# A change to a kernel

A Trainium2 kernel in raw Bass. Each change is traced through the code before it is run; then its result is given, and at the end why.

## The inputs

From the reference program:

~~~python
D_MODEL = 1024
BATCH = 1
SEQ = 256
DEPTH = 2
HEAD_DIM = 64
A_HEADS = D_MODEL // 256
B_HEADS = D_MODEL // 256
C_HEADS = D_MODEL // 128
A_WIDTH = A_HEADS * HEAD_DIM
B_WIDTH = B_HEADS * HEAD_DIM
C_WIDTH = C_HEADS * HEAD_DIM
D_MIX = A_WIDTH + B_WIDTH + C_WIDTH
CHUNK = 128
LN_EPS = 1e-5
RW_DECAY_LORA = 64
RW_A_LORA = 64
RW_GATE_LORA = 128
GN_EPS = 64e-5
C_KV_GROUPS = 2
C_Q_PER_GROUP = C_HEADS // C_KV_GROUPS
C_KV_WIDTH = C_KV_GROUPS * HEAD_DIM
CMP_BLOCK = 32
CMP_STRIDE = 16
CMP_HIDDEN = 2 * HEAD_DIM
SLC_BLOCK = 64
SLC_TOPK = 16
WINDOW = 512
Q_BLOCK = 128
NEG_INF = -1e30
FORCE = 1e4
ROPE_THETA = 500000.0
ROPE_DIM = HEAD_DIM // 4
D_FF = 2816
N_EXPERTS = 8
TOP_K = 2
PLE_DIM = 256
RMS_EPS = 1e-6
N_DENSE = (DEPTH + 1) // 2
N_MOE = DEPTH // 2
A_SIZES = (A_WIDTH, A_WIDTH)
B_SIZES = (B_WIDTH, B_WIDTH, B_WIDTH, RW_DECAY_LORA, RW_A_LORA, RW_GATE_LORA)
C_SIZES = (C_WIDTH,) + (C_KV_WIDTH,) * 6 + (3 * C_HEADS,)
A_COLS = 2 * A_WIDTH
N_MIXERS = 4
def setup_inputs(seed=0):
    out = dict(first_inputs(seed))
    for name, value in second_inputs(seed + 1).items():
        if name != "x":
            out[name + "_2"] = value
    return out
def setup_inputs(seed=0):
    import zlib
    import numpy as np
    out = dict(_drawn_inputs(seed))
    spreads = {}
    factors = {'router_b': 2.801,
     'ada_b_2': 3.617,
     'fox_fb_2': 28.376,
     'pool_scale_2': 3.31,
     'ret_gn_g_2': 3.85,
     'conv_b_2': 8.0,
     'conv_ln_g_2': 3.672,
     'conv_ln_b_2': 42.986}
    for name, (base, spread) in spreads.items():
        noise = np.random.default_rng([zlib.crc32(name.encode()), seed]).standard_normal(out[name].shape)
        drawn = base * np.exp(spread * noise) if base else spread * noise
        out[name] = __import__('jax').numpy.asarray(drawn.astype(out[name].dtype))
    for name, factor in factors.items():
        out[name] = (out[name] * factor).astype(out[name].dtype)
    return out
~~~

## The kernel

This version passes the check below. Parts that the changes do not touch are left out, as marked.

~~~python
import contextlib
import math
import numpy as np
import concourse.bass as bass
from concourse import mybir
from concourse.mybir import EngineType
F32 = mybir.dt.float32
I32 = mybir.dt.int32
ALU = mybir.AluOpType
ACT = mybir.ActivationFunctionType
AXX = mybir.AxisListType.X
WORKERS = (EngineType.PE, EngineType.Activation, EngineType.DVE)
P = 128
SEQ, D = 256, 1024
NT = SEQ // P
KD = D // P
HD = 64
# ... lines 18 to 20 left out
SLOT = 3072
ADA_TILES = 16
NSLOT = 11
NWALK = 4
COLS = SLOT // KD
# ... lines 26 to 31 left out
TILES1 = -(-DIN1 // COLS)
TILES2 = -(-DIN2 // COLS)
# ... lines 34 to 40 left out
class Queue:
# ... lines 42 to 45 left out
        self.count, self.met, self.before, self.key = {}, {}, None, f"start_{self.name}"
        self.ins, self.unsignalled = None, False
    def part(self, stage):
        self.close()
        self.key = f"{stage}_{self.name}"
# ... lines 51 to 55 left out
    def wait_ge(self, *signals):
        self.close()
        if not self.book.counting:
            for s in signals:
                self.until(*self.book.value[s])
# ... lines 61 to 63 left out
    def __call__(self, op, *args, **kw):
        self.close()
        if self.ordered and self.before is not None:
# ... lines 67 to 70 left out
    def then_inc(self, signal):
        assert self.unsignalled
        self.unsignalled = False
        n = self.count[self.key] = self.count.get(self.key, 0) + 1
        if not self.book.counting:
            self.ins.then_inc(self.book.sem(self.key), 1)
            assert signal is None or self.book.value[signal] == (self.key, n), signal
        elif signal is not None:
            assert signal not in self.book.value, signal
            self.book.value[signal] = (self.key, n)
        self.before = (self.key, n)
    def load(self, dst, src, into, signal):
        self.close()
        key = f"landed_{into}"
        n = self.count[key] = self.count.get(key, 0) + 16
        if self.book.counting:
            self.book.value[signal] = (key, n)
        else:
            self.q.dma_start(dst, src).then_inc(self.book.sem(key), 16)
    def apart(self):
        self.close()
        self.met, self.before = {}, None
class Carve:
    def __init__(self, mem, at=0):
        self.mem, self.at, self.size = mem, at, mem.shape[1]
    def __call__(self, *dims):
        n = math.prod(dims)
        ap = self.mem[:, self.at:self.at + n]
        self.at += n
        assert self.at <= self.size, (self.at, self.size)
        if len(dims) == 2:
            ap = ap.rearrange("p (a b) -> p a b", a=dims[0])
        elif len(dims) == 3:
            ap = ap.rearrange("p (a b c) -> p a b c", a=dims[0], b=dims[1])
        elif len(dims) == 4:
            ap = ap.rearrange("p (a b c d) -> p a b c d", a=dims[0], b=dims[1], c=dims[2])
        return ap
def spread(ap, axis, n):
    ap = ap.unsqueeze(axis)
    shape = list(ap.shape)
    shape[axis] = n
    return ap.to_broadcast(shape)
def fields(table, at=0):
    out = {}
    for name, width in table:
        out[name] = (at, width)
        at += width
    return out, at
def const_arrays():
    s = np.arange(P)[:, None]
    t = np.arange(P)[None, :]
    f = np.float32
    both, one, two = {}, {}, {}
    both["ident"] = (s == t)
    both["tri"] = (s <= t)
# ... lines 126 to 131 stand in the diff
    both["inv1"] = np.broadcast_to((1.0 / (f(500000.0) ** (np.arange(0, 16, 2, dtype=f) / f(16)))).astype(f)[None], (P, 8))
    both["inv2"] = np.broadcast_to((f(10000.0) ** (-np.arange(32, dtype=f) / f(32))).astype(f)[None], (P, 32))
    same = (s // 64 == t // 64)
    one["tri64"] = (s <= t) & same
    one["shift"] = (t == s + 1)
    one["carry"] = (s == P - 1) & (t == 0)
    strict, incl = (s < t) & same, (s <= t) & same
    one["mask4"] = np.concatenate([strict, incl, strict, incl], 1)
    one["levels"] = np.concatenate(
        [((s // (2 * b) == t // (2 * b)) & (s % (2 * b) < b) & (t % (2 * b) >= b)) for b in (1, 2, 4, 8, 16, 32)], 1)
    one["half"] = (np.arange(P)[:, None] // 64 == np.arange(2)[None, :])
    tok = np.arange(P)[:, None, None] + P * np.arange(NT)[None, :, None]
    end = (np.arange(NCMP) * 16 + 31)[None, None, :]
    one["cmp01"] = (end <= tok).reshape(P, -1)
    one["cmpneg"] = np.where(end <= tok, 0.0, NEG).reshape(P, -1)
    sk = np.arange(SEQ)[:, None]
    tk = np.arange(SEQ)[None, :]
    band = []
    for w in POOLW:
        m = ((sk <= tk) & (sk > tk - w)) / np.minimum(tk + 1, w).astype(f) - (sk == tk)
        band += [m[:P], m[P:, P:]]
    two["band"] = np.concatenate(band, 1)
    decay = []
    for h in range(4):
        lg = math.log(1.0 - 2.0 ** (-5.0 - h))
        m = np.where(sk <= tk, np.exp(lg * np.maximum(tk - sk, 0)), 0.0) * HD ** -0.5
        decay += [m[:P], m[P:, P:]]
    two["decay"] = np.concatenate(decay, 1)
    return tuple({k: np.ascontiguousarray(v, dtype=f) for k, v in part.items()} for part in (both, one, two))
def const_places():
    both, one, two = const_arrays()
    places, shared = fields([(k, v.shape[1]) for k, v in both.items()])
# ... lines 164 to 169 left out
SMALL1 = [("kc_w2", 64), ("vc_w2", 64), ("pos", 16), ("lora", 512), ("g_up", 256), ("wst", 512), ("bs", 4)]
# ... lines 171 to 174 left out
def build(nc, d):
    V, S, T, G = nc.vector, nc.scalar, nc.tensor, nc.gpsimd
    book = Book(nc)
    pe, dve, act = Queue(book, T, "pe", False), Queue(book, V, "dve", True), Queue(book, S, "act", True)
    sp, pool = Queue(book, nc.sync, "sp", False), Queue(book, G, "pool", False)
# ... lines 180 to 182 left out
    places, shared_width, width1, width2 = const_places()
# ... lines 184 to 189 left out
    cst = sb("constants", max(width1, width2))
    stat = sb("stat", 64 + 4 * 48)
# ... lines 192 to 196 left out
    mods = sb("modulation", 2 * 48 + 16 + KD)
# ... lines 198 to 203 left out
    ps = nc.alloc_psum_tensor("ps", [P, 8, 512], F32)[:, :, :]
    cact, gains = mods[:, 112:112 + KD], mods[:, 96:112]
# ... lines 206 to 214 left out
    def C(name):
        at, n = places[name]
        return cst[:, at:at + n]
    def stats(n):
        return stat[:, 64 + 48 * n:112 + 48 * n]
# ... lines 220 to 239 left out
    def mm(out, stationary, moving, start=True, stop=True):
        return pe(T.matmul, out, stationary, moving, start=start, stop=stop)
    def turn(b, col, src):
        return pe(T.transpose, ps[:, b, col:col + P], src, C("ident"))
    def bank(b, **split):
        return ps[:, b, :].rearrange(f"p ({' '.join(split)} t) -> p {' '.join(split)} t", **split)
    HALVES, PLE_PARTS = ((0, 512), (512, 512)), ((0, COLS), (COLS, COLS), (2 * COLS, D - 2 * COLS))
    def act_squares(s, parts=HALVES, ready="{s}.h{i}{e}"):
        act.part("norm")
        act(S.activation, stat[:, 14:15], stat[:, 13:14], ACT.Sqrt)
        for i in range(NT):
            sums = stat[:, 16 + 4 * i:20 + 4 * i]
            for e, (at, n) in enumerate(parts):
                act.wait_ge(ready.format(s=s, i=i, e=e, n=2 * e + i))
                act(S.activation, xn[:, i, at:at + n], h[:, i, at:at + n], ACT.Square, scale=D ** -0.5,
                    accum_out=sums[:, e:e + 1])
                if e < len(parts) - 1:
                    act.then_inc(f"{s}.square{i}{e}")
            act.wait_ge(f"{s}.sum{i}")
            act(S.activation, stat[:, i:i + 1], sums[:, 0:1], ACT.Sqrt, bias=sums[:, len(parts) - 1:len(parts)]).then_inc(f"{s}.root{i}")
    def dve_sums(s, i, parts=HALVES):
        dve.part("norm")
        sums = stat[:, 16 + 4 * i:20 + 4 * i]
# ... lines 263 to 266 left out
    def dve_norm(s, parts=HALVES):
        for i in range(NT):
            dve_sums(s, i, parts)
            dve.wait_ge(f"{s}.root{i}")
            dve(V.reciprocal, stat[:, i:i + 1], stat[:, i:i + 1])
            dve(V.tensor_scalar, diag[:, i, :], C("ident"), stat[:, i:i + 1], None, ALU.mult).then_inc(f"{s}.diag{i}")
    def dve_natural(s):
        dve.part("norm")
        for i in range(NT):
            dve(V.tensor_scalar, xn[:, i, :], h[:, i, :], stat[:, i:i + 1], None, ALU.mult)
        dve.then_inc(f"{s}.natural")
    def pe_turn_h(s):
        pe.part("turn")
        for i in range(NT):
            pe.wait_ge(f"{s}.diag{i}")
            for q in range(2):
                for k in range(4):
                    mm(ps[:, 2 * i + q, k * P:(k + 1) * P], h[:, i, (4 * q + k) * P:(4 * q + k + 1) * P], diag[:, i, :])
                pe.then_inc(f"{s}.turned{i}{q}")
    def dve_scale_xt(s, mult):
        dve.part("turn")
        for i in range(NT):
            for q in range(2):
                dve.wait_ge(f"{s}.turned{i}{q}")
# ... lines 291 to 293 left out
    def dve_modulate_xt(s, mult, add):
        dve.part("turn")
        for i in range(NT):
            dve.wait_ge(f"{s}.turned{i}0")
# ... lines 298 to 301 left out
    def act_modulate_xt(s, mult, add):
        act.part("turn")
        act.wait_ge(f"{s}.modulation")
        for i in range(NT):
            act.wait_ge(f"{s}.turned{i}1")
# ... lines 307 to 312 left out
    def act_copy_xt(s):
        act.part("turn")
        for i in range(NT):
            for q in range(2):
                act.wait_ge(f"{s}.turned{i}{q}")
                act(S.copy, xt[:, 4 * q:4 * q + 4, i * P:(i + 1) * P], bank(2 * i + q, k=4))
            act.then_inc(f"{s}.xt{i}")
    def pe_win(s, t, i, where, width):
        pe.part("win")
        n = min(COLS, width - t * COLS)
# ... lines 323 to 333 left out
    def act_z(s, t, i, z, width):
        act.part("win")
        n = min(COLS, width - t * COLS)
        act.wait_ge(f"{s}.proj{t}{i}")
        act(S.copy, z[:, i, t * COLS:t * COLS + n], ps[:, (2 * t + i) % 2, 0:n]).then_inc(f"{s}.z{t}{i}")
    def pe_wout(s, turned, where):
        pe.part("wout")
        for c in range(3):
            w = slot(where[c])
            pe.wait_ge(f"{s}.wout{c}")
            for i in range(NT):
                if c == 0:
                    pe.wait_ge(f"{turned}.xt{i}")
# ... lines 347 to 360 left out
    def dve_head_norm(x, n, width, eps, tmp, st, s):
        s1_, s2_ = st[:, 0:n], st[:, 8:8 + n]
        dve(V.tensor_reduce, s1_, x, AXX, ALU.add)
# ... lines 364 to 366 left out
        dve(V.tensor_reduce, s2_, tmp, AXX, ALU.add)
# ... lines 368 to 394 left out
    def act_rope_sin(e):
        _, a, k, _ = rope_buffers(e)
        act.part("rope")
        act.wait_ge(f"rope.angle{e}")
        act(S.activation, (sin1, sin2)[e], a, ACT.Sin)
        act(S.activation, k, a, ACT.Abs).then_inc(f"rope.abs{e}")
    def dve_rope_turn(e):
# ... lines 402 to 404 left out
        dve(V.tensor_scalar, k, k, -1.0, math.pi / 2, ALU.mult, ALU.add).then_inc(f"rope.turned{e}")
    def act_rope_cos(e):
        _, _, k, _ = rope_buffers(e)
        act.part("rope")
        act.wait_ge(f"rope.turned{e}")
        act(S.activation, (cos1, cos2)[e], k, ACT.Sin).then_inc(f"rope.ready{e}")
# ... lines 411 to 421 left out
    def dve_softmax_shift(sc, heads, st, s):
        mx, n = st[:, 0:heads], sc.shape[2]
        dve(V.tensor_reduce, mx, sc, AXX, ALU.max)
# ... lines 425 to 428 left out
    def dve_softmax_sum(sc, heads, st, s):
        sm = st[:, 16:16 + heads]
        dve.wait_ge(f"{s}.exp")
        dve(V.tensor_reduce, sm, sc, AXX, ALU.add)
# ... lines 433 to 561 left out
        act(S.copy, at_kT, bank(6, a=2)).then_inc(f"at.kT{l}")
# ... lines 563 to 571 left out
    def pe_at_turn_pairs(l, i):
# ... lines 573 to 576 left out
        pe.then_inc(f"at.turned{l}{i}")
    def act_at_pairs(l, i):
        act.part("at")
        act.wait_ge(f"at.turned{l}{i}")
# ... lines 581 to 584 left out
    def dve_at_blocks(l):
        dve.part("at")
        dve.wait_ge(f"at.x2{l}1")
        for a in range(4):
            for hh in range(2):
                dve(V.tensor_tensor, at_blk[:, a, 8 * hh:8 * hh + 8, :],
                    at_x2[:, a, 16 * hh:16 * hh + 240].rearrange("p (n l b) -> p b l n", l=8, b=2)[:, 0],
                    spread(s1("pos")[:, 8 * hh:8 * hh + 8], 2, 15), ALU.add)
# ... lines 593 to 666 left out
        act(S.copy, at_pct, bank(6, a=4)).then_inc(f"at.pct{l}")
# ... lines 668 to 776 left out
        act(S.copy, rw_loT, bank(2, c=2)).then_inc(f"rw.loT{l}")
# ... lines 778 to 798 left out
    def dve_rw_keys(l):
# ... lines 800 to 804 left out
        dve(V.tensor_reduce, rw_ss, per_head(rw_tmp), AXX, ALU.add)
# ... lines 806 to 819 left out
    def pe_rw_cum(l):
# ... lines 821 to 828 left out
        pe.then_inc(f"rw.total{l}")
# ... lines 830 to 833 left out
    def act_rw_decays(l):
# ... lines 835 to 838 left out
        act(S.activation, rw_wn, cum, ACT.Exp, scale=-1.0)
        act(S.activation, rw_wi, cum, ACT.Exp).then_inc(f"rw.ewi{l}")
        act.wait_ge(f"rw.total{l}")
# ... lines 842 to 871 left out
        act(S.copy, dst, bank(b, a=2, i=NT)).then_inc(f"rw.{name}T{l}")
# ... lines 873 to 891 left out
    def dve_rw_first(l):
# ... lines 893 to 895 left out
        dve(V.tensor_tensor, rw_invT, spread(C("ident"), 1, 8), rw_lev, ALU.subtract).then_inc(f"rw.first{l}")
# ... lines 897 to 997 left out
        act(S.copy, rw_gT, bank(2, a=2)).then_inc(f"rw.gT{l}")
# ... lines 999 to 1019 left out
    def dve_rw_chunks(l):
# ... lines 1021 to 1025 left out
        for c in (1, 2):
            for lo_p in (0, 64):
                dve(V.tensor_tensor, rw_e[lo_p:lo_p + 64, c - 1],
                    ps[lo_p:lo_p + 64, 2 + c % 2, 0:128].rearrange("p (a d) -> p a d", a=2),
                    spread(C("ident")[lo_p:lo_p + 64, lo_p:lo_p + 64], 1, 2), ALU.add)
# ... lines 1031 to 1059 left out
                   rw_state[lo_p:lo_p + 64, c, hh // 2, :])
        pe.then_inc(f"rw.read{l}")
    def dve_rw_out(l):
        dve.part("rw")
        yv = rw_y.rearrange("p i (a b d) -> p i a b d", a=2, b=2)
        dve.wait_ge(f"rw.read{l}")
        for par in range(2):
            src = ps[:, 4 + par, 0:256].rearrange("p (i a d) -> p i a d", i=2, a=2)
            dve(V.tensor_tensor, yv[64:128, 0, :, par, :], yv[64:128, 0, :, par, :], src[64:128, 0], ALU.add)
            dve(V.tensor_tensor, yv[:, 1, :, par, :], yv[:, 1, :, par, :], src[:, 1], ALU.add)
        dve_head_norm(per_head(rw_y), 8, HD, 64e-5, per_head(rw_gnat), rw_st, f"rw{l}")
    def act_rw_norm_root(l):
        act.part("rw")
        act_root(rw_st[:, 8:16], 8, f"rw{l}")
    def dve_rw_bonus(l):
        dve.part("rw")
        dve(V.tensor_tensor, rw_gnat, rw_r, rw_k2, ALU.mult)
        dve(V.tensor_tensor, rw_gnat, rw_gnat, spread(r1("r_k"), 1, NT), ALU.mult)
        dve(V.tensor_reduce, rw_ss, per_head(rw_gnat), AXX, ALU.add)
        for i in range(NT):
            dve(V.tensor_tensor, rw_t2[:, i, :].rearrange("p (h d) -> p h d", h=4),
                rw_v[:, i, :].rearrange("p (h d) -> p h d", h=4), spread(rw_ss[:, 4 * i:4 * i + 4], 2, HD), ALU.mult)
    def dve_rw_finish(l):
        dve.part("rw")
        dve_head_scale(per_head(rw_y), 8, HD, rw_st, f"rw{l}")
        dve(V.tensor_tensor, rw_y, rw_y, spread(r1("gn_g"), 1, NT), ALU.mult)
        dve(V.tensor_tensor, rw_y, rw_y, spread(r1("gn_b"), 1, NT), ALU.add)
        dve(V.tensor_tensor, rw_y, rw_y, rw_t2, ALU.add)
        dve.wait_ge(f"rw.gg{l}")
        dve(V.tensor_tensor, xn[:, :, 256:512], rw_y, rw_gg, ALU.mult).then_inc(f"rw.out{l}")
    fw = Carve(zbuf)
    ff_silu, ff_hid = fw(2, SEQ), fw(2, SEQ)
# ... lines 1092 to 1098 stand in the diff
        if j > 1:
            pe.wait_ge(f"{s}.hid{j - 2}")
# ... lines 1101 to 1110 stand in the diff
        act.wait_ge(f"{s}.up{j}")
        if j > 1:
            act.wait_ge(f"{s}.hid{j - 2}")
        act(S.activation, ff_silu[:, j % 2, :], ps[:, j % 2, 0:SEQ], ACT.Silu).then_inc(f"{s}.silu{j}")
    def dve_ff_hid(s, j):
        dve.part("ff")
        dve.wait_ge(f"{s}.silu{j}")
        if j > 1:
            dve.wait_ge(f"{s}.down{j - 2}")
        dve(V.tensor_tensor, ff_hid[:, j % 2, :], ff_silu[:, j % 2, :], ps[:, 2 + j % 2, 0:SEQ], ALU.mult).then_inc(f"{s}.hid{j}")
    def pe_ff_down(s, j):
        w = slot(j % NSLOT)
        pe.part("ff")
        pe.wait_ge(f"{s}.hid{j}")
        for i in range(NT):
            for q in range(2):
                mm(ps[:, 4 + 2 * i + q, :], ff_hid[:, j % 2, i * P:(i + 1) * P], w[:, 2 * D + q * 512:2 * D + (q + 1) * 512],
                   j == 0, j == FB - 1)
                if j == FB - 1:
                    pe.then_inc(f"{s}.out{i}{q}")
        if j < FB - 1:
# ... lines 1132 to 1144 stand in the diff
        for j in range(FB):
            if j + 1 < FB:
                act_ff_silu(s, j + 1)
            if ada is not None and j < ADA_TILES:
                act_ada_load(s, ada, j)
    def act_ada_load(s, ada, n):
        if n == 0:
            act.wait_ge(*xt_ready(s, 1))
        if n > 1:
            act.wait_ge(f"{s}.adasum{n - 2}")
        for part in range(2):
            act.load(ada_half[n % 2][part], d["ada"][ada][n][:, part * HALF_W:(part + 1) * HALF_W], f"ada{n % 2}", f"{s}.ada{n}")
# ... lines 1157 to 1181 stand in the diff
        for j in range(FB):
            if j < NSLOT:
                sp.wait_ge(*slot_free[j])
            else:
                sp.wait_ge(f"{s}.down{j - NSLOT}")
            sp.load(slot(j % NSLOT), tiles[first + j], f"slot{j % NSLOT}", f"{s}.block{j}")
    NPIECE, RING_PIECES = FB // 2, 5
    PIECE_HOME = [1, 2, 3, 4, 0]
    pieces = ring.rearrange("p s n -> p (s n)")[:, 0:RING_PIECES * 2 * SLOT].rearrange("p (s n) -> p s n", s=RING_PIECES)
    LANES = [(0, 1, 2, 3, 4), (5, 6, 7)]
    def lane(x):
        return 0 if x in LANES[0] else 1
    def turn_in_lane(x):
        return LANES[lane(x)].index(x)
    def before(x):
        return LANES[lane(x)][turn_in_lane(x) - 1] if turn_in_lane(x) else None
    def after_in_lane(x):
        return LANES[lane(x)][turn_in_lane(x) + 1] if turn_in_lane(x) + 1 < len(LANES[lane(x)]) else None
    def piece(n):
        return pieces[:, PIECE_HOME[n % RING_PIECES], :]
    def piece_up(n, half, k, block, blocks):
        at = 2 * D * half + 2 * P * k + (block % 2) * P
        return piece(n)[:, at:at + blocks * P]
    def piece_down(n, block, q):
        at = 4 * D + (block % 2) * D + q * 512
        return piece(n)[:, at:at + 512]
    def wave_jobs(cap):
        if cap == P:
            return [[(0, P, 0, 2 * p, 2)] for p in range(NPIECE)]
        if cap == 64:
            waves = [[(64 * g, 64, 0, 4 * w + 2 * g, 2) for g in range(2)] for w in range(NPIECE // 2)]
            return waves + [[(64 * g, 64, 0, FB - 2 + g, 1) for g in range(2)]]
# ... lines 1214 to 1239 left out
    def aux_order():
        slots, done, waiting = {}, {}, []
        for x in range(1, NE):
            start = FIRST_WAVE[before(x)] if before(x) is not None else 0
            waiting += [(2 * FIRST_WAVE[x] - 1, 2 * start, ("gather", x, half), None) for half in range(2)]
        for x in range(NE):
            b = before(x)
            waiting += [(2 * LAST_WAVE[x] + 2, 2 * FIRST_WAVE[x] + 2, ("gates", x, i), None if b is None else ("scatter", b, 3))
# ... lines 1248 to 1250 left out
        for slot_ in range(2 * len(WAVES)):
            ready = [t for t in waiting if t[1] <= slot_ and (t[3] is None or t[3] in done)]
# ... lines 1253 to 1276 left out
    ro_sm = stat[:, 48:48 + NT]
    def expert_tokens(x, k):
        return mo_xg[lane(x)][:, turn_in_lane(x) % 2, k * CAP[x]:(k + 1) * CAP[x]]
    def pe_route():
# ... lines 1281 to 1290 left out
        mm(ps[:, 5, NE:2 * NE], C("ones"), ro_sel[:, 0, :], False, True)
        mm(ps[:, 5, 2 * NE:3 * NE], C("ones"), ro_sel[:, 0, :], True, False)
        mm(ps[:, 5, 2 * NE:3 * NE], C("ones"), ro_sel[:, 1, :], False, True)
# ... lines 1294 to 1296 left out
    def dve_beats(out, x, n):
# ... lines 1298 to 1301 left out
        dve(V.tensor_tensor, eq, eq, C("before").rearrange("p (e j) -> p e j", e=NE)[:, 0:n, 0:n], ALU.mult)
        dve(V.tensor_tensor, gt, gt, eq, ALU.add)
        dve(V.tensor_reduce, out, gt, AXX, ALU.add)
    def dve_route():
# ... lines 1306 to 1311 left out
        dve(V.tensor_reduce, ro_sm, ro_L, AXX, ALU.max)
# ... lines 1313 to 1317 left out
    def dve_order():
# ... lines 1319 to 1322 left out
        dve(V.tensor_reduce, ro_idx, ro_tmp, AXX, ALU.add)
        dve(V.tensor_scalar, order_i, ro_idx, float(NPIECE), None, ALU.mult).then_inc("route.order")
        for i in range(NT):
            dve(V.tensor_tensor, ro_tmp, ro_one, spread(ro_pv[:, i, :], 1, NE), ALU.mult)
            dve(V.tensor_reduce, ro_pos[:, :, i], ro_tmp, AXX, ALU.add)
# ... lines 1328 to 1330 left out
        dve(V.tensor_reduce, ro_idx, ro_tmp, AXX, ALU.add)
        dve(V.tensor_tensor, ro_idx, ro_idx, C("room"), ALU.add)
        dve(V.tensor_reduce, ro_sm[:, 0:1], ro_idx, AXX, ALU.max)
# ... lines 1334 to 1339 left out
        dve(V.tensor_reduce, ro_sm, ro_ex, AXX, ALU.add)
        dve(V.reciprocal, ro_sm, ro_sm)
        dve(V.tensor_tensor, ro_ex, ro_ex, spread(ro_sm, 2, NE), ALU.mult)
        for i in range(NT):
            dve(V.tensor_tensor, ro_tmp, ro_one, spread(ro_ex[:, i, :], 1, NE), ALU.mult)
            dve(V.tensor_reduce, ro_gate[:, :, i], ro_tmp, AXX, ALU.add)
# ... lines 1346 to 1350 left out
    def sp_moe():
# ... lines 1352 to 1357 left out
        def load(n, part, at, freed, value):
            x, p = PIECES[n]
            if n < RING_PIECES:
                sp.wait_ge(*free[2 * PIECE_HOME[n]], *free[2 * PIECE_HOME[n] + 1])
            else:
                sp.until(freed, value)
            src = d["moe"][p if book.counting else order[x] + p]
            sp.load(piece(n)[:, at], src[:, at], f"{part}{n % RING_PIECES}", f"moe.{part}{n}")
        for n in range(len(PIECES) + 1):
            if n < len(PIECES):
                load(n, "up", slice(0, 4 * D), "moe_waves", PIECE_WAVES[n - RING_PIECES] + 1)
            if n:
                load(n - 1, "down", slice(4 * D, 6 * D), "moe_freed", n - RING_PIECES)
# ... lines 1371 to 1411 left out
    def act_mo_gates(x, i):
# ... lines 1413 to 1415 left out
        if before(x) is not None:
# ... lines 1417 to 1463 left out
    def pe_mo_up(g):
        x, w, jobs = WAVES[g]
        pe.part("mo")
        for _, _, _, block, _ in jobs:
            pe.wait_ge(f"moe.up{PIECES.index((x, block // 2))}")
# ... lines 1469 to 1482 left out
        pe.then_inc(f"mo.up{g}")
    def act_mo_silu(g):
        rows, n = wave_shape(g)
        act.part("mo")
        act.wait_ge(f"mo.up{g}")
        if g > 1:
            act.wait_ge(f"mo.turned{g - 2}")
        act(S.activation, mo_hid[0:rows, g % 2, 0:n * P], ps[0:rows, g % 2, 0:n * P], ACT.Silu).then_inc(f"mo.silu{g}")
    def dve_mo_hid(g):
        rows, n = wave_shape(g)
        dve.part("mo")
        dve.wait_ge(f"mo.silu{g}")
        dve(V.tensor_tensor, mo_hid[0:rows, g % 2, 0:n * P], mo_hid[0:rows, g % 2, 0:n * P], ps[0:rows, g % 2, 2 * P:2 * P + n * P],
            ALU.mult).then_inc(f"mo.hid{g}")
    def pe_mo_turn(g):
# ... lines 1498 to 1501 left out
        for b in range(n):
            pe(T.transpose, ps[:, 6, b * P:b * P + rows], mo_hid[0:rows, g % 2, b * P:(b + 1) * P], C("ident")[0:rows, 0:rows])
        pe.then_inc(f"mo.turned{g}")
    def act_mo_turn(g):
        rows, n = wave_shape(g)
        act.part("mo")
        act.wait_ge(f"mo.turned{g}")
# ... lines 1509 to 1514 left out
    def pe_mo_down(n):
# ... lines 1516 to 1518 left out
        if p == 0 and before(x) is not None:
# ... lines 1520 to 1532 left out
    def act_mo_y(x):
        act.part("mo")
        act.wait_ge(f"mo.down{PIECES.index((x, NPIECE - 1))}")
        if before(x) is not None:
# ... lines 1537 to 1580 left out
    def pe_spread_gates():
        T.wait_ge(book.sem("all_rep"), 2)
        for n in range(4):
            i, e0 = divmod(n, 2)
            for e in range(4):
                t = T.matmul(ps[:, n, e * P:(e + 1) * P], al_rep[:, i, 4 * e0 + e, :], C("ident"), start=True, stop=True)
# ... lines 1587 to 1597 left out
    def pe_all_up(n):
        landed, value = book.value[f"moe.up{n // 2}"]
# ... lines 1600 to 1621 left out
    def act_all_silu(n):
# ... lines 1623 to 1625 left out
        S.activation(al_silu[:, n % 2, :], ps[:, n % 2, 0:SEQ], ACT.Silu).then_inc(book.sem("all_silu"), 1)
# ... lines 1627 to 1647 left out
    pl_sg = Carve(zbuf)(2, COLS)
    pl_pT = slot(PLE_UP_SLOT)[:, 2 * D:2 * D + 2 * SEQ].rearrange("p (k t) -> p k t", k=2)
    def ple_columns(n):
        c, i = divmod(n, 2)
        return c, i, c * COLS, min(COLS, D - c * COLS)
    def pe_ple(l):
# ... lines 1654 to 1656 left out
        for n in range(6):
# ... lines 1658 to 1671 left out
            pe.then_inc(f"{s}.up{n}")
# ... lines 1673 to 1681 left out
    def dve_ple(l):
        s = f"ple{l}"
        dve.part("ple")
        for n in range(6):
            _, i, at, width = ple_columns(n)
            dve.wait_ge(f"{s}.sig{n}", f"{s}.up{n}")
            dve(V.tensor_tensor, pl_sg[:, i, 0:width], pl_sg[:, i, 0:width], ps[:, 6 + n % 2, 0:width], ALU.mult).then_inc(f"{s}.mul{n}")
            dve(V.tensor_tensor, h[:, i, at:at + width], h[:, i, at:at + width], pl_sg[:, i, 0:width], ALU.add).then_inc(f"{s}.add{n}")
    def sp_ple(l, free):
        s = f"ple{l}"
        sp.wait_ge(*free[PLE_UP_SLOT])
        sp.load(slot(PLE_UP_SLOT)[:, 0:2 * D + 2 * SEQ], d["ple_proj"][l], f"slot{PLE_UP_SLOT}", f"{s}.up_w")
        for c in range(3):
            n = KD * min(COLS, D - c * COLS)
            sp.wait_ge(*free[PLEG[c]])
            sp.load(slot(PLEG[c])[:, 0:n], d["ple_gate"][l, c, :, 0:n], f"slot{PLEG[c]}", f"{s}.gate_w{c}")
    ad_rep = Carve(work, 16000)(16, P)
    def dve_adapt(l):
        dve.part("adapt")
        mod = mods[:, 48 * l:48 * l + 48]
        dve.wait_ge(f"small2{l}")
        dve(V.tensor_tensor, mod, mod, s2("ada_b"), ALU.add)
        for e, (at, name) in enumerate(((8, "g_mix"), (32, "g_ffn"))):
            o = gains[:, 8 * e:8 * e + 8]
            dve(V.tensor_scalar, o, mod[:, at:at + 8], 1.0, None, ALU.add)
            dve(V.tensor_tensor, o, o, s2(name), ALU.mult).then_inc(f"{('mixb', 'ffnb')[e]}{l}.modulation")
    def dve_adapt_gates(l):
        dve.part("adapt")
        mod = mods[:, 48 * l:48 * l + 48]
        for g, at in enumerate((16, 40)):
            dve(V.tensor_copy, ad_rep[:, 8 * g:8 * g + 8, :], spread(mod[:, at:at + 8], 2, P))
        dve.then_inc(f"adapt{l}.rep")
    def pe_adapt(l):
        pe.part("adapt")
        pe.wait_ge(f"adapt{l}.rep")
        for q in range(4):
            for e in range(4):
                mm(ps[:, 4 + q, e * P:(e + 1) * P], ad_rep[:, 4 * q + e, :], C("ident"))
# ... lines 1720 to 1737 left out
    def pe_cf_turn(l):
# ... lines 1739 to 1743 left out
        pe.then_inc(f"cf.turned{l}")
    def act_cf_turn(l):
        act.part("cf")
        act.wait_ge(f"cf.turned{l}", f"cf.pad{l}")
# ... lines 1748 to 1772 left out
        dve(V.tensor_copy, cf_y, bank(2, i=2)).then_inc(f"cf.y{l}")
# ... lines 1774 to 1782 left out
    def act_cf_out(l):
        act.part("cf")
        act.wait_ge(f"cf.normed{l}")
        act(S.activation, xn[:, :, 768:1024], cf_y, ACT.Silu).then_inc(f"cf.out{l}")
# ... lines 1787 to 1790 left out
    def pe_fx_turn(l, which):
# ... lines 1792 to 1797 left out
        pe.then_inc(f"fx.turned{l}{which}")
    def act_fx_turn(l, which):
        act.part("fx")
        act.wait_ge(f"fx.turned{l}{which}")
# ... lines 1802 to 1815 left out
        act(S.activation, fx_e1, fx_e1, ACT.Exp, scale=-1.0).then_inc(f"fx.exp{l}")
# ... lines 1817 to 1830 left out
    def pe_fx_sums(l):
# ... lines 1832 to 1835 left out
        mm(ps[:, 3, 4:8], C("ones"), fx_lf[:, 0, :], False, True)
        pe.then_inc(f"fx.cum{l}")
        for pair in range(2):
            pe.wait_ge(f"fx.kT{l}" if pair == 0 else f"fx.cq{l}")
            for e in range(2):
# ... lines 1841 to 1843 left out
                mm(ps[:, b, e * SEQ + P:(e + 1) * SEQ], fx_rep[:, hh, :], C("ones"), False, True)
# ... lines 1845 to 1914 left out
        act(S.copy, po_dT, bank(5, a=2)).then_inc(f"po.dT{l}")
# ... lines 1916 to 1943 left out
    def pe_re_turn(l, which):
# ... lines 1945 to 1949 left out
        pe.then_inc(f"re.turned{l}{which}")
    def act_re_turn(l, which):
        act.part("re")
        act.wait_ge(f"re.turned{l}{which}")
# ... lines 1954 to 1981 left out
        dve(V.tensor_copy, re_o, bank(6, i=2))
        dve_head_norm(per_head(re_o), 8, HD, 1e-6, per_head(re_t1), stats(1), f"re{l}")
    def act_re_gate(l):
        act.part("re")
        act.wait_ge(f"mixb{l}.z61", f"re.rotated{l}1")
        act(S.activation, re_gate, z2[:, :, 2308:2564], ACT.Silu).then_inc(f"re.gate{l}")
# ... lines 1988 to 1992 left out
        dve_head_scale(per_head(re_o), 8, HD, stats(1), f"re{l}")
        dve(V.tensor_tensor, re_o, re_o, spread(s2("gn_g"), 1, NT), ALU.mult)
        dve.wait_ge(f"re.gate{l}")
        dve(V.tensor_tensor, xn[:, :, 512:768], re_o, re_gate, ALU.mult).then_inc(f"re.out{l}")
    def pe_turn_mixed(s, outs):
        pe.part("turn")
        pe.wait_ge(*outs)
        for i in range(NT):
            for q in range(2):
                for k in range(4):
                    turn(2 * i + q, k * P, xn[:, i, (4 * q + k) * P:(4 * q + k + 1) * P])
                pe.then_inc(f"{s}.turned{i}{q}")
    def outs1(l):
        return f"ga.out{l}", f"rw.out{l}", f"at.out{l}11"
    def outs2(l):
        return f"cf.out{l}", f"fx.out{l}1", f"po.out{l}", f"re.out{l}"
    def dve_residual(s, after, which=None):
        dve.part("residual")
        for i in range(NT):
            for q in range(2):
                dve.wait_ge(f"{s}.out{i}{q}")
                if which is None:
                    dve_add_residual(i, q, ps[:, 4 + 2 * i + q, :])
                else:
                    dve_gated_add(which, i, q, ps[:, 4 + 2 * i + q, :])
                dve.then_inc(f"{after}.h{i}{q}")
    def pe_mixers1(l):
        s = f"mix{l}"
        def win(t, i):
            pe_win(s, t, i, WIN1, DIN1)
        pe_turn_h(s)
# ... lines 2024 to 2029 stand in the diff
        win(2, 1)
        win(3, 0)
        pe_rw_shift(l, 0, 1)
        pe_rw_shift(l, 1, 1)
        win(3, 1)
        win(4, 0)
        pe_rw_turn_lo(l)
        win(4, 1)
        pe_rw_lora(l)
        win(5, 0)
        win(5, 1)
        pe_ga_mix(l)
        pe_rw_cum(l)
        win(6, 0)
        pe_at_turn_q(l, 0, "raw")
        pe_at_turn_q(l, 1, "raw")
        for e in range(3):
            pe_rw_turn(l, e)
        win(6, 1)
        pe_rw_turn(l, 3)
        pe_at_turn_k(l)
        win(7, 0)
        for e in range(3):
            pe_rw_prod(l, e)
        win(7, 1)
        pe_at_turn_q(l, 0, "rot")
        pe_at_turn_q(l, 1, "rot")
        for e in range(3, 8):
            pe_rw_prod(l, e)
        pe_at_turn_pairs(l, 0)
        pe_at_turn_pairs(l, 1)
# ... lines 2061 to 2079 left out
        pe_at_values(l, 0, 0)
        pe_rw_xlx(l, 5)
        for e in range(4):
            pe_at_scores(l, 0, 1, e)
        pe_rw_hv(l)
        pe_at_weights(l, 0, 1, 0)
        pe_at_weights(l, 0, 1, 1)
        pe_rw_solve(l)
        pe_at_weights(l, 0, 1, 2)
        pe_at_weights(l, 0, 1, 3)
        pe_rw_inside(l)
        pe_at_values(l, 0, 1)
        pe_rw_turn_g(l)
        pe_at_scores(l, 1, 0, 0)
        pe_at_scores(l, 1, 0, 1)
        pe_rw_chunks(l)
        pe_at_weights(l, 1, 0, 0)
        pe_at_weights(l, 1, 0, 1)
        pe_rw_state(l, 1)
        pe_at_values(l, 1, 0)
        pe_rw_state(l, 2)
        for e in range(4):
            pe_at_scores(l, 1, 1, e)
        pe_rw_read(l)
        for c in range(4):
            pe_at_weights(l, 1, 1, c)
        pe_at_values(l, 1, 1)
        pe_turn_mixed(f"out{l}", outs1(l))
        pe_wout(s, f"out{l}", WOUT1)
        pe_turn_h(f"ffn{l}")
    def act_mixers1(l):
        s = f"mix{l}"
# ... lines 2112 to 2130 stand in the diff
        act_rw_lo_copy(l)
        z(4, 1)
        act_ga_root(l)
        z(5, 0)
        act_rw_wa(l)
        z(5, 1)
        act_rw_root(l)
        act_rw_decays(l)
        z(6, 0)
        act_at_q(l, 0, "raw")
        act_at_q(l, 1, "raw")
        for e in range(3):
            act_rw_turn(l, e)
        z(6, 1)
        act_rw_turn(l, 3)
        act_at_k(l)
        z(7, 0)
        z(7, 1)
        act_at_gates(l)
        act_at_q(l, 0, "rot")
        act_at_q(l, 1, "rot")
        act_at_pairs(l, 0)
        act_at_pairs(l, 1)
        act_rw_first(l)
        act_rw_lx(l, 1)
        act_at_hidden(l)
        act_at_compressed(l)
        act_rw_lx(l, 2)
        act_at_cmp_exp(l)
        act_rw_lx(l, 3)
        act_at_cmp_turn(l)
        act_rw_lx(l, 4)
        act_at_exp(l, 0, 0)
        act_at_weights(l, 0, 0, 0)
        act_at_weights(l, 0, 0, 1)
        act_rw_lx(l, 5)
        act_at_exp(l, 0, 1)
        for c in range(4):
            act_at_weights(l, 0, 1, c)
        act_rw_turn_g(l)
        act_at_exp(l, 1, 0)
        act_at_weights(l, 1, 0, 0)
        act_at_weights(l, 1, 0, 1)
        act_at_exp(l, 1, 1)
        for c in range(4):
            act_at_weights(l, 1, 1, c)
        act_rw_norm_root(l)
        act_copy_xt(f"out{l}")
        act_squares(f"ffn{l}")
# ... lines 2180 to 2192 stand in the diff
                dve_rope_turn(e)
        for c in range(2):
            for i in range(NT):
                dve_rw_mix(l, i, c)
        dve_ga_norm(l)
        dve_ga_affine(l)
        dve_rw_wa(l)
        dve_rw_keys(l)
        dve_rw_wx(l)
        dve_rw_keys2(l)
        dve_ga_out(l)
        dve_rw_factors(l)
        dve_at_rotate_q(l)
        dve_at_pairs(l)
        dve_at_rotate_k(l)
        for e in range(8):
            dve_rw_prod(l, e)
        dve_rw_first(l)
        dve_at_blocks(l)
        dve_rw_level(l, 1)
        dve_at_hidden(l)
        dve_rw_inverse(l, 1)
        dve_rw_level(l, 2)
        dve_at_cmp_mask(l)
        dve_rw_inverse(l, 2)
        dve_rw_level(l, 3)
        dve_at_cmp_weights(l)
        dve_rw_inverse(l, 3)
        dve_rw_level(l, 4)
        dve_at_cmp_out(l)
        for e in range(2):
            dve_at_mask(l, 0, 0, e)
# ... lines 2225 to 2234 left out
        dve_at_sum(l, 0, 1)
        dve_rw_solve(l)
        dve_rw_inside(l)
        dve_at_out(l, 0, 1)
        for e in range(2):
            dve_at_mask(l, 1, 0, e)
        dve_at_shift(l, 1, 0)
        dve_rw_chunks(l)
        dve_at_sum(l, 1, 0)
        dve_rw_state(l, 1)
        dve_at_out(l, 1, 0)
        dve_rw_state(l, 2)
        for e in range(4):
            dve_at_mask(l, 1, 1, e)
        dve_at_shift(l, 1, 1)
        dve_rw_out(l)
        dve_rw_bonus(l)
        dve_at_sum(l, 1, 1)
        dve_rw_finish(l)
        dve_at_out(l, 1, 1)
        dve_residual(s, f"ffn{l}")
        dve_norm(f"ffn{l}")
        dve_scale_xt(f"ffn{l}", column(l, "g_ffn"))
        if l == 1:
            dve_natural("ffn1")
    def sp_mixers1(l, free):
        s = f"mix{l}"
        def win(t):
            n = KD * min(COLS, DIN1 - t * COLS)
            sp.load(slot(WIN1[t])[:, 0:n], d["w_in"][l, t, :, 0:n], f"slot{WIN1[t]}", f"{s}.win{t}")
        for t in range(2):
# ... lines 2266 to 2272 stand in the diff
        sp.load(slot(ROWS_SLOT)[:, 0:d["rows1"].shape[1]], d["rows1"][l:l + 1].to_broadcast([P, d["rows1"].shape[1]]),
                f"slot{ROWS_SLOT}", f"rows{l}")
        sp.wait_ge(*free[SMALL_SLOT])
        sp.load(slot(SMALL_SLOT)[:, 0:n_small1], d["small1"][l], f"slot{SMALL_SLOT}", f"small{l}.columns")
        sp.load(slot(SMALL_SLOT)[:, n_small1:n_small1 + 512], d["rows1b"][l:l + 1].to_broadcast([P, 512]),
                f"slot{SMALL_SLOT}", f"small{l}")
        for t in range(2, TILES1):
            sp.wait_ge(f"{s}.proj{t - 2}1")
            win(t)
        for tag, where, t in (("kc", KC_SLOT, 6), ("vc", VC_SLOT, 7)):
            sp.wait_ge(f"{s}.proj{t}1")
            sp.load(slot(where)[:, 0:2048], d[f"{tag}_w1"][l], f"slot{where}", f"{tag}{l}")
        for c, freed in enumerate((f"at.kc{l}", f"at.vc{l}", f"{s}.used0")):
            sp.wait_ge(freed)
            sp.load(slot(WOUT1[c]), d["w_out"][l, c], f"slot{WOUT1[c]}", f"{s}.wout{c}")
    def slots_after_mixers1(l):
        done = (*outs1(l), "rope.ready1")
        return [(f"mix{l}.out11",), (f"mix{l}.used1",), (f"rw.out{l}",), (*outs1(l), f"at.blocks{l}")] + [done] * 7
    def pe_mixers2(l):
        s = f"mixb{l}"
        def win(t, i):
            pe_win(s, t, i, WIN2, DIN2)
        pe_turn_h(s)
        win(0, 0)
        win(0, 1)
        win(1, 0)
        win(1, 1)
        pe_adapt(l)
        win(2, 0)
        pe_cf_turn(l)
        win(2, 1)
# ... lines 2304 to 2333 left out
    def act_mixers2(l):
# ... lines 2335 to 2337 left out
        mod = mods[:, 48 * l:48 * l + 48]
        act_squares(s)
        act_modulate_xt(s, gains[:, 0:8], mod[:, 0:8])
# ... lines 2341 to 2372 left out
        act_squares(f"ffnb{l}")
        act_modulate_xt(f"ffnb{l}", gains[:, 8:16], mod[:, 24:32])
    def dve_mixers2(l):
        s = f"mixb{l}"
        mod = mods[:, 48 * l:48 * l + 48]
        dve_adapt(l)
        dve_norm(s)
        dve_modulate_xt(s, gains[:, 0:8], mod[:, 0:8])
# ... lines 2381 to 2405 left out
        dve_modulate_xt(f"ffnb{l}", gains[:, 8:16], mod[:, 24:32])
    def sp_mixers2(l, free):
        s = f"mixb{l}"
        def win(t):
            n = KD * min(COLS, DIN2 - t * COLS)
            sp.load(slot(WIN2[t])[:, 0:n], d["w_in2"][l, t, :, 0:n], f"slot{WIN2[t]}", f"{s}.win{t}")
        n_rows = d["rows2"].shape[1]
        sp.wait_ge(*free[SMALL2_SLOT])
        sp.load(slot(SMALL2_SLOT)[:, 0:n_small2], d["small2"][l], f"slot{SMALL2_SLOT}", f"small2{l}.columns")
        sp.load(slot(SMALL2_SLOT)[:, n_small2:n_small2 + n_rows], d["rows2"][l:l + 1].to_broadcast([P, n_rows]),
                f"slot{SMALL2_SLOT}", f"small2{l}")
        for t in range(3):
            sp.wait_ge(*free[t])
            win(t)
        for t in range(3, TILES2):
            sp.wait_ge(f"{s}.proj{t - 3}1")
            win(t)
        for c, t in enumerate((4, 5, 6)):
            sp.wait_ge(f"{s}.proj{t}1")
            sp.load(slot(WOUT2[c]), d["w_out2"][l, c], f"slot{WOUT2[c]}", f"{s}.wout{c}")
    def slots_after_mixers2(l):
        return [(f"mixb{l}.out11",), (f"mixb{l}.used0",), (f"mixb{l}.used1",)] + [outs2(l)] * 8
    def dve_final(s, parts, out, signal):
        dve.wait_ge(f"{s}.gain")
        for i in range(NT):
            dve_sums(s, i, parts)
            dve.part("final")
            dve.wait_ge(f"{s}.root{i}")
            dve(V.reciprocal, stat[:, i:i + 1], stat[:, i:i + 1])
            for q in range(2):
                at = slice(q * 512, (q + 1) * 512)
                dve(V.scalar_tensor_tensor, out=out[:, i, at], in0=h[:, i, at], scalar=stat[:, i:i + 1],
                    in1=slot(FINAL_SLOT)[:, at], op0=ALU.mult, op1=ALU.mult).then_inc(f"{signal}{i}{q}")
    def sp_final(s, n, free):
# ... lines 2440 to 2446 stand in the diff
        after = [(f"ffn0.down{NSLOT + n}",) for n in range(NSLOT - 1)] + [("ffn0.out11",)]
        sp_ple(0, after)
        sp_mixers1(1, [("ple0.up5",), ("ple0.gate1",), ("ple0.gate3",), ("ple0.gate5",)])
        sp.wait_ge(*outs1(1))
        sp.load(cst[:, shared_width:width2], d["const2"], "const", "const2")
        sp_moe()
        after = [("ple1.h11",)] * NSLOT
        sp_ple(1, after)
        sp_final("final1", 0, after[FINAL_SLOT][0])
        sp_mixers2(0, [("ple1.up5",), ("ple1.gate1",), ("ple1.gate3",), ("ple1.gate5",)])
        sp_ff("ffnb0", d["ffn2"], 0, slots_after_mixers2(0))
        after = [(f"ffnb0.down{NSLOT + n}",) for n in range(NSLOT - 1)] + [("ffnb0.out11",)]
        sp_mixers2(1, after)
        sp_ff("ffnb1", d["ffn2"], FB, slots_after_mixers2(1))
        sp_final("final2", 1, f"ffnb1.down{NSLOT + FINAL_SLOT}")
        for i in range(NT):
            sp.wait_ge(f"final2.out{i}1")
# ... lines 2464 to 2470 stand in the diff
        pe_ple(0)
        pe_mixers1(1)
        pe_route()
        pe.wait_ge("route.most")
    def pe_second():
        pe.wait_ge("ple1.h11")
        pe_turn_h("ple1")
        pe_ple(1)
        for l in range(2):
            pe_mixers2(l)
            pe_ff(f"ffnb{l}", 1 if l == 0 else None)
    def act_first():
        act.wait_ge("one")
        act_mixers1(0)
        act_ff("ffn0", 0)
        act_squares("ple0")
        act_ple(0)
        act_mixers1(1)
        act_route()
        act.wait_ge("route.most")
    def act_second():
        act_squares("ple1")
        act_ple(1)
        act_squares("final1", PLE_PARTS, "ple1.add{n}")
        for l in range(2):
            act_mixers2(l)
            act_ff(f"ffnb{l}", 1 if l == 0 else None)
        act_squares("final2")
    def dve_first():
        dve(V.memset, stat[:, 13:14], 1.0).then_inc("one")
        dve_mixers1(0)
        dve.wait_ge("c.silu")
# ... lines 2503 to 2511 left out
    def dve_second():
# ... lines 2513 to 2521 left out
        dve_final("final2", HALVES, xn, "final2.out")
# ... lines 2523 to 2556 left out
def column_tiles(w, cols=COLS):
# ... lines 2558 to 2571 left out
def ffn_tiles(w1, w3, w2):
    E = w1.shape[0]
# ... lines 2574 to 2578 left out
def expert_pieces(w1, w3, w2):
    E, n = w1.shape[0], FB // 2
    up = [w.reshape(E, KD, P, n, 2 * P).transpose(0, 3, 2, 1, 4).reshape(E, n, P, 2 * D) for w in (w1, w3)]
    down = w2.reshape(E, n, 2, P, D).transpose(0, 1, 3, 2, 4).reshape(E, n, P, 2 * D)
    return np.concatenate(up + [down], axis=3).reshape(E * n, P, 6 * D)
# ... lines 2584 to 2586 left out
    return np.concatenate([np.asarray(values[n], np.float32).reshape(2, P, w) for n, w in table], axis=2)
def pack_rows(table, values):
    return np.concatenate([values[n].reshape(2, w) for n, w in table], axis=1)
def lay_out(a):
    both, one, two = const_arrays()
# ... lines 2592 to 2602 left out
    pos = a["nsa_cmp_pos"].reshape(2, 16, 2, HD).transpose(0, 2, 3, 1).reshape(2, P, 16)
    router = a["router_w"].reshape(1, KD, P, NE).transpose(0, 2, 1, 3).reshape(1, P, KD * NE)
    small1 = pack(SMALL1, {
        "kc_w2": a["nsa_kc_w2"], "vc_w2": a["nsa_vc_w2"], "pos": pos, "lora": lora, "g_up": a["rw_g_up"],
# ... lines 2607 to 2628 left out
    return {
        "const1": np.concatenate(list(both.values()) + list(one.values()), 1), "const2": np.concatenate(list(two.values()), 1),
        "x": a["x"].reshape(NT, P, D).transpose(1, 0, 2),
        "pos": np.concatenate([tokens(a["positions"]), tokens(a["positions_2"])], 1),
# ... lines 2633 to 2637 left out
        "small2": small2, "rows2": rows2, "cols": cols.transpose(1, 0, 2), "c": c[0], "ada": column_tiles(a["ada_w_2"]),
# ... lines 2639 to 2656 left out
~~~

## The check

Each version is built for the chip and then run in the instruction-level simulator with its race detector on. The run must end, and the outputs must be finite and agree with the reference within bounds. A version can fail by a data race, a semaphore race, a deadlock, NaN or inf, wrong values, a read of memory that it has not written, or a refusal by the build. The simulator fills memory that was never written with NaN and refuses most reads of bytes that still belong to an earlier tile.

## Change 1, to the kernel above

~~~diff
--- before.py
+++ after.py
@@ -126,6 +126,7 @@
     diag = np.where(t <= s, 0.0, NEG)
     both["causal"] = np.concatenate([diag, np.zeros((P, P)), diag], 1)
     both["ones"] = np.ones((P, P))
+    both["quarters"] = (np.arange(P)[:, None] % 32 == np.arange(32)[None, :])
     both["before"] = np.broadcast_to((np.arange(8)[None, :] < np.arange(8)[:, None]).reshape(1, 64), (P, 64))
     both["slots"] = np.broadcast_to(np.arange(P)[None, :], (P, P))
     both["room"] = np.broadcast_to(np.array([P - n for n in CAP])[None], (P, NE))
@@ -1092,7 +1093,9 @@
     HALF_W = KD * COLS // 2
     ada_half = [[fw(HALF_W), fw(HALF_W)], [fw(HALF_W), xn_flat[:, 0:HALF_W]]]
     ada_sum = xn_flat[:, HALF_W:HALF_W + COLS]
-    def pe_ff_up(s, j, turned):
+    ada_parts = stat[:, 64:64 + 12 * ADA_TILES]
+    ADA_TOTAL = ADA_TILES + 3
+    def pe_ff_up(s, j, total):
         w = slot(j % NSLOT)
         pe.part("ff")
         pe.wait_ge(f"{s}.block{j}")
@@ -1101,10 +1104,10 @@
         for half in range(2):
             for k in range(KD):
                 mm(ps[:, 2 * half + j % 2, 0:SEQ], w[:, half * D + k * P:half * D + (k + 1) * P], xt[:, k, :], k == 0, k == KD - 1)
-        if turned is not None:
-            pe.wait_ge(f"{s}.adasum{turned}")
-            for g in range(3):
-                mm(ps[:, 2 + j % 2, SEQ + g:SEQ + g + 1], ada_sum[:, g * P:(g + 1) * P], C("ones")[:, 0:1])
+        if total:
+            pe.wait_ge(f"{s}.adasum{ADA_TILES - 1}")
+            for q in range(4):
+                mm(ps[32 * q:32 * q + 32, 2 + j % 2, SEQ:SEQ + 48], C("quarters"), ada_parts.rearrange("p (g q) -> p g q", q=4)[:, :, q])
         pe.then_inc(f"{s}.up{j}")
     def act_ff_silu(s, j):
         act.part("ff")
@@ -1132,13 +1135,10 @@
             pe.then_inc(f"{s}.down{j}")
     def pe_ff(s, ada):
         pe.wait_ge(*xt_ready(s, 1))
-        pe_ff_up(s, 0, None)
+        pe_ff_up(s, 0, False)
         for j in range(FB):
             if j + 1 < FB:
-                n = j - 2
-                if ada is not None and 0 <= n - 2 < ADA_TILES:
-                    pe.wait_ge(f"{s}.mod{n - 2}")
-                pe_ff_up(s, j + 1, n if ada is not None and 0 <= n < ADA_TILES else None)
+                pe_ff_up(s, j + 1, ada is not None and j + 1 == ADA_TOTAL)
             pe_ff_down(s, j)
     def act_ff(s, ada):
         act_ff_silu(s, 0)
@@ -1157,25 +1157,24 @@
     def dve_ada_sum(s, n):
         dve.part("ada")
         dve.wait_ge(f"{s}.ada{n}")
-        if n:
-            dve.wait_ge(f"{s}.up{n + 2}")
         for k in range(KD):
             row = ada_half[n % 2][k // 4].rearrange("p (k n) -> p k n", k=4)[:, k % 4, :]
             if k == 0:
                 dve(V.tensor_scalar, ada_sum, row, cact[:, 0:1], None, ALU.mult)
             else:
                 dve(V.scalar_tensor_tensor, out=ada_sum, in0=row, scalar=cact[:, k:k + 1], in1=ada_sum, op0=ALU.mult, op1=ALU.add)
-        dve.then_inc(f"{s}.adasum{n}")
+        turned = ada_half[n % 2][0][:, 0:COLS]
+        dve(V.transpose, turned, ada_sum)
+        dve(V.tensor_reduce, ada_parts[:, 12 * n:12 * n + 12], turned.rearrange("p (c b) -> p c b", b=32), AXX,
+            ALU.add).then_inc(f"{s}.adasum{n}")
     def dve_ff(s, ada):
         dve_ff_hid(s, 0)
         for j in range(FB):
             if j + 1 < FB:
                 dve_ff_hid(s, j + 1)
-                n = j - 2
-                if ada is not None and 0 <= n < ADA_TILES:
+                if ada is not None and j + 1 == ADA_TOTAL:
                     dve.part("ada")
-                    dve(V.tensor_copy, mods[:, 48 * ada + 3 * n:48 * ada + 3 * n + 3],
-                        ps[:, 2 + (j + 1) % 2, SEQ:SEQ + 3]).then_inc(f"{s}.mod{n}")
+                    dve(V.tensor_copy, mods[:, 48 * ada:48 * ada + 48], ps[:, 2 + (j + 1) % 2, SEQ:SEQ + 48])
             if ada is not None and 1 <= j <= ADA_TILES:
                 dve_ada_sum(s, j - 1)
     def sp_ff(s, tiles, first, slot_free):
@@ -2024,6 +2023,8 @@
         for t in range(2):
             win(t, 0)
             win(t, 1)
+        if l == 0:
+            pe.wait_ge("const1")
         win(2, 0)
         pe_rw_shift(l, 0, 0)
         pe_rw_shift(l, 1, 0)
@@ -2112,19 +2113,20 @@
         def z(t, i):
             act_z(s, t, i, z1, DIN1)
         if l == 0:
-            act_squares(s, HALVES, "x")
-            for e in range(2):
-                act_rope_sin(e)
-            for e in range(2):
-                act_rope_cos(e)
-            act.part("start")
-            act.wait_ge("c")
-            act(S.activation, cact, cact, ACT.Silu).then_inc("c.silu")
+            act_squares(s, HALVES, "x{i}")
         else:
             act_squares(s, PLE_PARTS, "ple0.add{n}")
         for t in range(4):
             z(t, 0)
             z(t, 1)
+            if l == 0 and t == 0:
+                for e in range(2):
+                    act_rope_sin(e)
+                for e in range(2):
+                    act_rope_cos(e)
+                act.part("start")
+                act.wait_ge("c")
+                act(S.activation, cact, cact, ACT.Silu).then_inc("c.silu")
         act_rw_lo(l)
         act_ga_gelu(l)
         z(4, 0)
@@ -2180,13 +2182,13 @@
     def dve_mixers1(l):
         s = f"mix{l}"
         if l == 0:
-            dve.wait_ge("const1")
+            dve.wait_ge("ident")
         dve_norm(s, HALVES if l == 0 else PLE_PARTS)
         if l == 0:
             dve.wait_ge("cols")
         dve_scale_xt(s, column(l, "g_mix"))
         if l == 0:
-            dve.wait_ge("pos")
+            dve.wait_ge("const1", "pos")
             for e in range(2):
                 dve_rope_angles(e)
             for e in range(2):
@@ -2266,7 +2268,7 @@
             sp.wait_ge(*free[t])
             win(t)
         if l == 0:
-            sp.load(cst[:, 0:width1], d["const1"], "const", "const1")
+            sp.load(cst[:, P:width1], d["const1"][:, P:width1], "const", "const1")
             sp.load(posi, d["pos"], "pos", "pos")
             sp.load(cact, d["c"], "c", "c")
         sp.wait_ge(*free[ROWS_SLOT])
@@ -2440,7 +2442,9 @@
         sp.wait_ge(free)
         sp.load(slot(FINAL_SLOT)[:, 0:D], d["g_final"][n:n + 1].to_broadcast([P, D]), f"slot{FINAL_SLOT}", f"{s}.gain")
     def sp_program():
-        sp.load(h, d["x"], "x", "x")
+        for i in range(NT):
+            sp.load(h[:, i, :], d["x"][:, i, :], f"x{i}", f"x{i}")
+        sp.load(cst[:, 0:P], d["const1"][:, 0:P], "ident", "ident")
         sp.load(cols.rearrange("p l n -> p (l n)"), d["cols"].rearrange("p l n -> p (l n)"), "cols", "cols")
         sp_mixers1(0, [()] * 4)
         sp_ff("ffn0", d["ffn"], 0, slots_after_mixers1(0))
@@ -2464,7 +2468,6 @@
             sp.load(d["out"][:, i, :], xn[:, i, :], "out", "stored")
         sp.wait_ge("stored")
     def pe_first():
-        pe.wait_ge("const1")
         pe_mixers1(0)
         pe_ff("ffn0", 0)
         pe_turn_h("ple0")
~~~

### Trace

1. Hunks in order.
   - Constants gain `quarters` [128,32] in `both`.
   - `ada_parts` = stat[:, 64:256], `ADA_TOTAL` = 19, and `pe_ff_up` takes a flag `total`.
   - The per-tile column matmuls become four matmuls at partitions 32q, bank 2+j%2, columns 256:304.
   - `pe_ff` loses `pe.wait_ge(f"{s}.mod{n - 2}")`.
   - `dve_ada_sum` loses the wait on `up{n + 2}` and gains a transpose and a reduce.
   - `dve_ff` makes one copy into 48 columns of `mods`, with no `mod` signal.
   - PE's `const1` wait moves to before `win(2, 0)`.
   - ACT's rope work and `c.silu` move after `z(0, 1)`.
   - DVE waits `ident` first and `const1` later.
   - The loads of `x` and `const1` are split in two.

2. Constant layout. `ident` is the first key of `both`, so it sits in columns 0:128. The `ident` load covers 0:P and the `const1` load covers P:width1, together every column. `quarters` adds 128 bytes a partition and is in the shared part, so the `const2` load at `shared_width` leaves it alone. Nothing overlaps.

3. Arithmetic of the sum. With COLS = 384, `V.transpose` treats 32x32 blocks: turned[32q+a, 32c+b] = ada_sum[32q+b, 32c+a]. The reduce over b gives parts[32q+a, 12n+c], a quadrant's sum for column 32c+a. Column 384n+32c+a belongs at mods[32(c%4)+a, 3n+c//4]. Index 12n+c equals 4(3n+c//4)+c%4, so `"p (g q) -> p g q", q=4` picks g = 3n+c//4 and q = c%4. `quarters` adds the four partitions equal mod 32, and the output goes to partitions 32q. For n = 0, 7 and 15 the first columns of parts are 0, 84 and 180; the last tile ends at 192, the width of `ada_parts`. The values are right.

4. Operand legality. Stationary is [128,32], moving is [128,48] with step 4, and outputs start at 0, 32, 64 and 96. The Trainium skill's TensorE page allows column tiles at exactly those starts. The transpose has 128 and 384, both multiples of 32, in SBUF. fp32 output in PSUM stays inside one bank (304 of 512 columns).

5. Accumulation flags. Does the `start=True` of the four matmuls spoil the up product in columns 0:256 of the same bank? That group has already issued its k = 7 matmul, and the PSUM page says only bits are cleared, not data. `hid19` still reads the right product.

6. Buffers of the sum. Tile n transposes into `ada_half[n % 2][0]`, whose rows k = 0..3 were consumed by earlier DVE instructions. The next load there waits `adasum{n - 2}`, now signalled by the reduce. `ada_sum` no longer has a PE reader, so dropping the `up{n + 2}` wait is harmless; DVE is an ordered queue.

7. `ada_parts` against `stats(n)`: stat is 64+4*48 = 256 wide, so they alias. PE reads parts in up 19; DVE's later mixer writes follow `hid19`, which needs `silu19` and so `up19`. The old contents are mixer statistics, finished before the residual. Ordered in both directions.

8. Deadlock over up 19. PE issues it at j = 18 after waiting `hid17` and `adasum15`. DVE runs hid 17 and then `dve_ada_sum(s, 15)` at j = 16. ACT loads tile 15 at j = 15 after silu 16, needing `adasum13`. No cycle forms.

9. Start of the program. `x{i}` formats to x0 and x1 with separate semaphores. DVE needs only ident for `diag`; PE reads `h` and `diag` after `diag{i}`, which follows ACT's wait on x{i}. Rope angles follow `const1` and `pos`. ACT's z(0) needs xt, which DVE makes before rope, so no cycle. The bodies of `pe_win` and `rope_buffers` are left out; `rope.ready1` among the conditions freeing ring slots is all that is visible of the latter's placement.

10. The removed `mod` wait. In the old code up j+1 waited `mod{j - 4}`, the copy out of the same bank written by up j-1. What protects the copy now? FB = 22, so up 19 writes bank 2+19%2 = 3, columns 256:304. DVE at j = 18 issues hid 19, signals it, and then issues the `tensor_copy` from `ps[:, 2 + (j + 1) % 2, SEQ:SEQ + 48]`, also bank 3, with no signal for anyone else.

11. The next PE writer of bank 3 is up 21 (half 1: 2+21%2 = 3), columns 0:256, all partitions. Its printed waits are `block21` and `hid{j - 2}` = `hid19`. PE's preceding work is up 20 (`hid18`) and down 19 (`hid19`). `hid19` is signalled before the copy runs, so none of these covers it. `block21` waits on `down10`, earlier still. `hid20` would come after the copy, but PE waits for that only in down 20, after up 21.

12. Is it only disjoint bytes? Columns 0:256 and 256:304 do not overlap, so values cannot be overwritten. The Trainium skill's PSUM page, however, makes bank × quadrant the unit: a TensorE write and a VectorE read in one bank × quadrant collide even at disjoint columns, and semaphores must guard by bank. Here all four quadrants are shared. The four matmuls of down 19 make actual overlap unlikely in time, but that is no ordering. The old wait was kept even for up 19 and up 20, which wrote no sum columns, so it kept banks apart there. `ffnb0` repeats the fault with ada = 1.

13. Weighing. The arithmetic, the aliasing and the start-up moves hold on the printed lines. The one access without an order is DVE's read of bank 3 against PE's up 21. The forecast is a PSUM bank conflict reported as a data race in `ffn0`; the doubt is whether the detector works by bank or by bytes and time.

Verdict before the run: it fails with a data race (chance of passing: 35 in 100).

### Result

The version failed with a data race.

~~~text
PsumBankConflict: PSUM bank conflict (core 0): PE WRITE(ps) and the earlier DVE READ(ps) both use PSUM bank 3, partitions 0-31, and nothing orders them: the earlier instruction is DVE instruction #436 and engine PE is only synchronized with DVE instructions through #435.
Prior Instruction I-5628 : DVE TensorCopy wait:S[ff_dve]>=20 out=[dt.float32@modulation_set:[[120, 128], [1, 48]]] in=[dt.float32@ps_set+1792:[[4096, 128], [1, 48]]]  update:S[ada_dve]++1
Current Instruction I-2855 :  PE Matmult out=[dt.float32@ps_set+1536:[[4096, 128], [1, 256]]] in=[dt.float32@transposed_set:[[2048, 128], [1, 256]], dt.float32@ring_set+31744:[[33792, 128], [1, 128]]] start_tensor_calc=True stop_tensor_calc=False tile_size=(128, 128) tile_position=(0, 0) 
~~~

## Trying a fix

Steps 10 to 12 found it. The copy, DVE #436 (`ff_dve` 20 is `hid19`), reads from 1792, bank 3; PE, synchronized through #435, writes at 1536 from ring offset 31744: `up21`, half 1, k = 0. A named signal and a PE wait there are needed.

~~~diff
--- before.py
+++ after.py
@@ -1139,4 +1139,6 @@
         for j in range(FB):
             if j + 1 < FB:
+                if ada is not None and j + 1 == ADA_TOTAL + 2:
+                    pe.wait_ge(f"{s}.mods")
                 pe_ff_up(s, j + 1, ada is not None and j + 1 == ADA_TOTAL)
             pe_ff_down(s, j)
@@ -1175,5 +1177,6 @@
                 if ada is not None and j + 1 == ADA_TOTAL:
                     dve.part("ada")
-                    dve(V.tensor_copy, mods[:, 48 * ada:48 * ada + 48], ps[:, 2 + (j + 1) % 2, SEQ:SEQ + 48])
+                    dve(V.tensor_copy, mods[:, 48 * ada:48 * ada + 48],
+                        ps[:, 2 + (j + 1) % 2, SEQ:SEQ + 48]).then_inc(f"{s}.mods")
             if ada is not None and 1 <= j <= ADA_TILES:
                 dve_ada_sum(s, j - 1)
~~~

`up21` now starts after the copy has completed, in both `ffn0` and `ffnb0`. The copy needs only `hid19` and PE's `up19`, so no cycle forms, and 21 is below FB = 22, so the wait is issued. Later `ada_dve` increments follow the counted ones in DVE's ordered queue. The run had already passed the start-up moves. The remaining risk is a hidden fault after `ffn0`, such as wrong sums or the reuse of `stat` in `ffnb0`. Chance of passing: 88 in 100.

The patched version passed the check.

The run confirms that a completion signal on the copy, awaited before `up21`, closes the conflict, and that no second fault was hidden in the simulator; the patched version was not run on a chip. The patch cures the fault and keeps the change whole. It gives up an overlap: half 0 of `up21` writes bank 1 and now waits for the copy too. The wait could stand in `pe_ff_up` instead, before half 1.

## Why change 1 failed

The deciding rule comes from the message and from the PSUM page of the Trainium skill: ordering goes by bank and quadrant, so disjoint columns do not help. Before the change, `pe.wait_ge(f"{s}.mod{n - 2}")` put each copy out of PSUM ahead of the next TensorE write to its bank.

On a chip an overlap would raise `PSUM_COLLISION` and could corrupt the read. Down 19's four matmuls and up 21's eight half-0 matmuls precede the write, so an actual overlap looks unlikely (not run).

The trace in hindsight. The forecast was right, by the real cause. Step 11 decided it: `hid19` is "signalled before the copy runs", and up 21 has no later DVE wait; step 12 supplied the bank rule. Both hold. In the kernel before the change the `mod` waits stood before up 5 to up 20, and the sums in up 3 to up 18. The result settles the doubt in step 13: the detector objects by bank, across disjoint columns. The patched version's pass supports steps 3, 5 and 7 to 9 in the simulator. Step 9 noted the left-out bodies of `pe_win` and `rope_buffers`; the finding did not rest on them.

To carry over. When a change drops a wait on a PSUM evacuation, find the next access by each other engine to that bank in the same quadrants, whatever its columns, and check that the signal it awaits comes from the evacuation itself or from an instruction ordered after it, not from one just before it.
